# A change to a kernel

A Trainium2 kernel in raw Bass. Each change is traced through the code before it is run; then its result is given, and at the end why.

## The inputs

From the reference program:

~~~python
D_MODEL = 1024
BATCH = 1
SEQ = 512
DEPTH = 2
DEC_BATCH = 8
DEC_SEQ = 1
PAST_LEN = 4096
PAGE_SIZE = 128
N_EVEN = (DEPTH + 1) // 2
N_ODD = DEPTH // 2
D_POOL = D_MODEL // 2
POOL_WINDOWS = (2, 4, 8, 16)
N_POOL_GROUPS = len(POOL_WINDOWS)
POOL_GROUP_DIM = D_POOL // N_POOL_GROUPS
POOL_HIST = max(POOL_WINDOWS) - 1
D_CONV = D_MODEL // 2
CONV_WIDTH = 3
CONV_HIST = CONV_WIDTH - 1
D_IN_EVEN = D_POOL + 3 * D_CONV
D_SGU = D_MODEL
CHUNK = 128
N_SGU_HEADS = 8
SGU_HEAD_DIM = D_SGU // N_SGU_HEADS
N_GROUPS = 4
EXPERTS_PER_GROUP = 4
N_EXPERTS = N_GROUPS * EXPERTS_PER_GROUP
TOP_K = 2
D_EXPERT = 512
EPS = 1e-6
kernel_name = "hybrid_pool_conv_sgu_hmoe_step"
_drawn_inputs = setup_inputs
def setup_inputs(seed: int = 0) -> dict:
    key = jax.random.key(seed)
    ks = jax.random.split(key, 24)
    f32 = jnp.float32
    def nrm(k, shape, scale):
        return jax.random.normal(k, shape, f32) * scale
    return {
        "x_prompt": nrm(ks[0], (BATCH, SEQ, D_MODEL), 1.0),
        "x_sample": nrm(ks[1], (DEC_BATCH, DEC_SEQ, D_MODEL), 1.0),
        "state_pool": nrm(ks[2], (N_EVEN, DEC_BATCH, POOL_HIST, D_POOL), 1.0),
        "state_conv": nrm(ks[3], (N_EVEN, DEC_BATCH, CONV_HIST, D_CONV), 1.0),
        "norm_mix": 1.0 + nrm(ks[4], (DEPTH, D_MODEL), 0.05),
        "w_in_even": nrm(ks[5], (N_EVEN, D_MODEL, D_IN_EVEN), D_MODEL ** -0.5),
        "w_pool": nrm(ks[6], (N_EVEN, N_POOL_GROUPS, POOL_GROUP_DIM, POOL_GROUP_DIM), POOL_GROUP_DIM ** -0.5),
        "pool_scale": 1.0 + nrm(ks[7], (N_EVEN, D_POOL), 0.1),
        "conv_w": nrm(ks[8], (N_EVEN, CONV_WIDTH, D_CONV), CONV_WIDTH ** -0.5),
        "w_out_even": nrm(ks[9], (N_EVEN, D_POOL + D_CONV, D_MODEL), (D_POOL + D_CONV) ** -0.5),
        "w_in_odd": nrm(ks[10], (N_ODD, D_MODEL, 2 * D_SGU), D_MODEL ** -0.5),
        "sgu_norm": 1.0 + nrm(ks[11], (N_ODD, D_SGU), 0.05),
        "w_sgu": nrm(ks[12], (N_ODD, N_SGU_HEADS, CHUNK, CHUNK), CHUNK ** -0.5),
        "b_sgu": 1.0 + nrm(ks[13], (N_ODD, N_SGU_HEADS, CHUNK), 0.1),
        "w_out_odd": nrm(ks[14], (N_ODD, D_SGU, D_MODEL), D_SGU ** -0.5),
        "norm_ffn": 1.0 + nrm(ks[15], (DEPTH, D_MODEL), 0.05),
        "w_router_group": nrm(ks[16], (DEPTH, D_MODEL, N_GROUPS), D_MODEL ** -0.5),
        "b_router_group": nrm(ks[17], (DEPTH, N_GROUPS), 0.01),
        "w_router_expert": nrm(ks[18], (DEPTH, D_MODEL, N_EXPERTS), D_MODEL ** -0.5),
        "b_router_expert": nrm(ks[19], (DEPTH, N_EXPERTS), 0.01),
        "w_gate": nrm(ks[20], (DEPTH, N_EXPERTS, D_MODEL, D_EXPERT), D_MODEL ** -0.5),
        "w_up": nrm(ks[21], (DEPTH, N_EXPERTS, D_MODEL, D_EXPERT), D_MODEL ** -0.5),
        "w_down": nrm(ks[22], (DEPTH, N_EXPERTS, D_EXPERT, D_MODEL), D_EXPERT ** -0.5),
        "norm_final": 1.0 + nrm(ks[23], (D_MODEL,), 0.05),
    }
def setup_inputs(seed=0):
    import zlib
    import numpy as np
    out = dict(_drawn_inputs(seed))
    spreads = {}
    factors = {'b_router_group': 6.733, 'b_router_expert': 4.366}
    for name, (base, spread) in spreads.items():
        noise = np.random.default_rng([zlib.crc32(name.encode()), seed]).standard_normal(out[name].shape)
        drawn = base * np.exp(spread * noise) if base else spread * noise
        out[name] = __import__('jax').numpy.asarray(drawn.astype(out[name].dtype))
    for name, factor in factors.items():
        out[name] = (out[name] * factor).astype(out[name].dtype)
    return out
~~~

## The kernel

This version passes the check below. Parts that the changes do not touch are left out, as marked.

~~~python
from contextlib import ExitStack
import concourse.bass as bass
from concourse import mybir
F32 = mybir.dt.float32
BF16 = mybir.dt.bfloat16
I32 = mybir.dt.int32
U32 = mybir.dt.uint32
ALU = mybir.AluOpType
ACT = mybir.ActivationFunctionType
AX_X = mybir.AxisListType.X
P = 128
D = 1024
SEQ = 512
NS = 8
T = SEQ + NS
PARTS = [(0, 2 * P), (2 * P, T)]
NT = 5
ROWS = [P, P, P, P, NS]
KC = D // P
NG, EPG = 4, 4
NE = NG * EPG
DE = 512
FC = DE // P
PH, CH = 15, 2
# ... lines 25 to 31 stand in the diff
BIG = -3.0e38
def need(eng, sem, count):
    if isinstance(count, int) and count <= 0:
        return
    eng.wait_ge(sem, count)
class Chain:
    def __init__(self, eng, sem):
        self.eng, self.sem, self.n = eng, sem, 0
    def __call__(self, ins):
        self.n += 1
        ins.then_inc(self.sem, 1)
        self.eng.wait_ge(self.sem, self.n)
def trunk(nc, x_prompt, x_sample, state_pool, state_conv, norm_mix, w_in_even, w_pool, pool_scale,
# ... lines 45 to 47 left out
    with ExitStack() as ctx:
        def sb(name, shape, dt=F32):
            return ctx.enter_context(nc.sbuf_tensor(name, shape, dt))
        def sem(name):
# ... lines 52 to 58 stand in the diff
        arena_a = sb("arena_a", [P, 16 * T])
        arena_b = sb("arena_b", [P, KC * T])
        arena_c = sb("arena_c", [P, NT * D])
# ... lines 62 to 66 left out
        pairs_b = sb("pairs_b", [P, NT, NE], BF16)
# ... lines 68 to 72 left out
        wr = sb("wr", [P, 2, KC, NG + NE])
        br = sb("br", [P, 2, NG + NE])
        per_layer = sb("per_layer", [P, 4 * P + 4 * NS * (PH + CH)])
        wpool_sb = per_layer[:, 0:512].rearrange("p (g d) -> p g d", g=4)
# ... lines 77 to 83 stand in the diff
        rs = sb("rs", [P, 5, NT])
        lg = sb("lg", [P, NT, NG + NE])
        lg2 = sb("lg2", [P, NT * 5, 4])
# ... lines 87 to 89 left out
        best = sb("best", [P, 3, NT * 5])
        ex = sb("ex", [P, NT, 2 * NG])
        ex2 = sb("ex2", [P, NT, NG])
# ... lines 93 to 106 stand in the diff
        jidx = sb("jidx", [P, MAX_OVER])
        thr = sb("thr", [P, 4])
        thr2 = sb("thr2", [P, 4])
        valid = sb("valid", [P, NT])
        table_f = sb("table_f", [P, 2 * TABLE + 1])
        table = sb("table", [P, 2 * TABLE + 1], I32)
# ... lines 113 to 123 left out
        xg = [arena_a[:, k * D:(k + 1) * D] for k in range(2)]
        xgT = arena_a[:, 2048:3072].rearrange("p (c s) -> p c s", c=KC)
        act_g = arena_a[:, 3072:3584]
        hid = arena_a[:, 3584:4096]
        hidT = arena_a[:, 4096:4608].rearrange("p (c s) -> p c s", c=FC)
        yg = [arena_a[:, k * D:(k + 1) * D] for k in range(8)]
        hT = arena_b[:, :].rearrange("p (c t) -> p c t", c=KC)
# ... lines 131 to 133 left out
        xs = arena_c[:, :].rearrange("p (j d) -> p j d", j=NT)
# ... lines 135 to 139 left out
        zeros = arena_c[:, 4608:5120]
        ps = ctx.enter_context(nc.psum_tensor("ps", [P, 8, 512], F32))
        def bank2(b):
            return ps[:, b:b + 2, :].rearrange("p b n -> p (b n)")
        ld_x = [sem(f"ld_x{j}") for j in range(NT)]
        ld_vec, ld_hist, ld_ws, ld_small = sem("ld_vec"), sem("ld_hist"), sem("ld_ws"), sem("ld_small")
        ld_g = [sem("ld_gsgu"), sem("ld_bsgu"), sem("ld_gfin")]
        ld_in = [[sem(f"ld_in{l}{q}") for q in range(4)] for l in range(2)]
        ld_out = [[sem(f"ld_out{l}{h}") for h in range(2)] for l in range(2)]
        ld_w = [[[sem(f"ld_w{l}{k}{p}") for p in range(2)] for k in range(3)] for l in range(2)]
        const_step, consts = sem("const_step"), sem("consts")
        dve_step = sem("dve_step")
        tails = sem("tails")
        vec_t, vec_e = sem("vec_t"), sem("vec_e")
        sq_done, rt_done, rc_done, xs_done = sem("sq_done"), sem("rt_done"), sem("rc_done"), sem("xs_done")
        tr_done, ev_d, ev_a = sem("tr_done"), sem("ev_d"), sem("ev_a")
        mm_done, mm_free = sem("mm_done"), sem("mm_free")
        z_done, conv_done, dif_done, yb_done = sem("z_done"), sem("conv_done"), sem("dif_done"), sem("yb_done")
        pool_mm, ya_done = sem("pool_mm"), sem("ya_done")
        ost_t, ost_e = sem("ost_t"), sem("ost_e")
        wo_done, x_upd = sem("wo_done"), sem("x_upd")
        vt_done, v_cp, v_sq, v_rt, vn_done = sem("vt_done"), sem("v_cp"), sem("v_sq"), sem("v_rt"), sem("vn_done")
        mix_mm, mix_done = sem("mix_mm"), sem("mix_done")
# ... lines 163 to 175 stand in the diff
        y_add, results_in = sem("y_add"), sem("results_in")
        fin_done, fin_st = sem("fin_done"), sem("fin_st")
        QUARTERS = [[2, 3, 0, 1], [2, 3, 0, 1]]
# ... lines 179 to 188 left out
        experts = [[expert_view(w, l) for w in (w_gate, w_up, w_down)] for l in range(2)]
        def load_pairs(eng):
            return NE // 2 + eng.value_load(table[0:1, 2 * TABLE:2 * TABLE + 1], min_val=0,
                                            max_val=MAX_OVER // 2)
        def run_blocks(eng, l, body):
            eng.wait_ge(slots_ok, l + 1)
# ... lines 195 to 205 left out
        def small_loads(sp):
            sp.dma_start(raw_hist, state_pool[0].rearrange("b t c -> (b t) c")).then_inc(ld_hist, 16)
            sp.dma_start(raw_chist, state_conv[0].rearrange("b t c -> (b t) c")).then_inc(ld_hist, 16)
            sp.dma_start(raw_ws, w_sgu[0].rearrange("h t s -> t h s")).then_inc(ld_ws, 16)
            sp.dma_start(wpool_sb[:, :, :], w_pool[0].rearrange("g c d -> c g d")).then_inc(ld_small, 16)
            for l in range(2):
                sp.dma_start(wr[:, l, :, 0:NG], w_rg[l].rearrange("(c p) e -> p c e", p=P)).then_inc(ld_small, 16)
                sp.dma_start(wr[:, l, :, NG:], w_re[l].rearrange("(c p) e -> p c e", p=P)).then_inc(ld_small, 16)
            sp.dma_start(br[:, :, 0:NG], b_rg.partition_broadcast(P)).then_inc(ld_small, 16)
            sp.dma_start(br[:, :, NG:], b_re.partition_broadcast(P)).then_inc(ld_small, 16)
# ... lines 216 to 218 left out
        def _(sp):
            xp = x_prompt[0].rearrange("(j p) d -> j p d", p=P)
            for j in range(NT):
                src = xp[j] if j < 4 else x_sample.rearrange("b s d -> (b s) d")
                sp.dma_start(x[0:ROWS[j], j, :], src).then_inc(ld_x[j], 16)
            def projections(l, w_in, w_out):
                for n in range(4):
                    if l == 1:
# ... lines 227 to 232 stand in the diff
                        small_loads(sp)
                for h in range(2):
                    if l == 1:
                        sp.wait_ge(moe[0]["y_mm"], 2 * pairs - 1 + h)
                    sp.dma_start(as_kn(half_buf[h], KC),
                                 w_out[0].rearrange("(c p) n -> p c n", p=P)[:, :, h * 512:(h + 1) * 512]
                                 ).then_inc(ld_out[l][h], 16)
            def load_weights(l, k, par, src):
                sp.dma_start(as_kn(wbuf[k][par], KC if k < 2 else FC), src).then_inc(ld_w[l][k][par], 16)
# ... lines 242 to 253 stand in the diff
                    for par in range(2):
                        b = 2 * i + par
                        e = sp.value_load(table[0:1, bass.ds(b, 1)], min_val=0, max_val=NE - 1)
                        for k, used in enumerate(("h1_mm", "h3_mm", "y_mm")):
                            sp.wait_ge(m[used], b - 1)
                            load_weights(l, k, par, experts[l][k][bass.ds(e, 1)].rearrange(
                                "a p c n -> (a p) c n"))
                return pairs
            projections(0, w_in_even, w_out_even)
# ... lines 263 to 268 stand in the diff
            step(pool.memset(ident[:, :], 0.0))
            step(pool.affine_select(out=ident[:, :], in_=ident[:, :], compare_op=ALU.not_equal, fill=1.0,
                                    base=0, pattern=[[-1, P]], channel_multiplier=1))
            step(pool.memset(ones[:, :], 1.0))
            pool.affine_select(out=before_b[:, :], in_=ones[:, :], compare_op=ALU.is_gt, fill=0.0,
                               base=0, pattern=[[1, P]], channel_multiplier=-1)
            pool.memset(ones_b[:, :], 1.0)
            pool.memset(zero16[:, :], 0.0)
            pool.affine_select(out=upto[:, :], in_=ones[:, :], compare_op=ALU.is_ge, fill=0.0,
                               base=0, pattern=[[1, P]], channel_multiplier=-1)
            flt = dict(allow_small_or_imprecise_dtypes=True)
            pool.memset(eps[:, :], EPS)
            pool.memset(ss[:, :, :], 1.0)
            pool.memset(lg[:, :, :], 0.0)
            pool.iota(pri[:, :], [[-1, 4]], base=4, channel_multiplier=0, **flt)
# ... lines 284 to 289 stand in the diff
            step(pool.affine_select(out=valid[:, NT - 1:NT], in_=ones[:, 0:1], compare_op=ALU.is_gt,
                                    fill=0.0, base=NS, pattern=[[0, 1]], channel_multiplier=-1))
# ... lines 292 to 301 stand in the diff
                m = moe[l]
                if l == 1:
                    pool.dma_start(g_sgu, sgu_norm[0].partition_broadcast(P)).then_inc(ld_g[0], 16)
                    pool.wait_ge(mm_done, 64)
# ... lines 306 to 331 stand in the diff
                    pool.wait_ge(m["y_a"], b)
                    pool.dma_start(yrows[bass.ds((b - 1) * P, P), :], yo[1 - par]
                                   ).then_inc(m["st_y"][1 - par], 16)
# ... lines 335 to 341 left out
                pool.wait_ge(m["ld_x"][0], 16 * pairs + 16)
                pool.sem_inc(results_in, 1)
                pool.wait_ge(results_in, l + 1)
                for j in range(NT):
                    for k in range(2):
                        q = 2 * j + k
                        if q >= 8:
# ... lines 349 to 355 stand in the diff
            def transpose_tile(ph, j, src, first_bank):
                for c in range(KC):
                    last = pe.transpose(ps[:, first_bank + c // 4, (c % 4) * P:(c % 4) * P + ROWS[j]],
                                        src[0:ROWS[j], c * P:(c + 1) * P], ident[0:ROWS[j], 0:ROWS[j]])
                return last
            def normed_tile(ph, j):
                n = NT * ph + j
                pe.wait_ge(xs_done, n + 1)
                need(pe, ev_d, n - 1)
                need(pe, ev_a, n - 1)
                transpose_tile(ph, j, xs[:, j, :], 4 + 2 * (j % 2)).then_inc(tr_done, 1)
            def project_in(l, extra):
                n = 32 * l
                for q in range(4):
                    w = as_kn(quarter_buf[q], KC)
                    pe.wait_ge(ld_in[l][q], 16)
                    for part, (t0, t1) in enumerate(PARTS):
# ... lines 373 to 375 left out
                        for mcol in range(4):
# ... lines 377 to 380 left out
                            last.then_inc(mm_done, 1)
                            n += 1
                            extra(n - 32 * l)
            def project_out(l, ready):
                for h in range(2):
                    pe.wait_ge(ld_out[l][h], 16)
                for j in range(NT):
# ... lines 388 to 395 left out
                    last.then_inc(wo_done, 1)
# ... lines 397 to 421 left out
            def experts_blocks(l):
                m = moe[l]
                def rows_T(b, par):
                    pe.wait_ge(m["ld_x"][par], 16 * (before_x + 1))
# ... lines 426 to 428 left out
                    last.then_inc(m["xT_mm"], 1)
                def up(kind, bank, b, par, i, done):
                    pe.wait_ge(ld_w[l][kind][par], 16 * (before_same(b, par, i) + 1))
# ... lines 432 to 436 left out
                def hidden_T(b):
# ... lines 438 to 441 left out
                    last.then_inc(m["hT_mm"], 1)
                def down(b, par, n):
                    pe.wait_ge(ld_w[l][2][par], 16 * n)
                    need(pe, m["hT_e"], b + 1)
                    need(pe, m["y_d"], b)
                    need(pe, m["y_a"], b)
                    w = as_kn(wbuf[2][par], FC)
                    for k in range(FC):
                        for h in range(2):
# ... lines 451 to 456 stand in the diff
                    nonlocal before_x
                    first = isinstance(b, int) and b == 0
                    pe.wait_ge(m["xT_d"], b + 1)
                    pe.wait_ge(m["xT_a"], b + 1)
                    need(pe, m["silu"], b)
# ... lines 462 to 467 stand in the diff
                        before_x = (b + 1) // 2 if isinstance(b, int) else i
                        rows_T(b + 1, 1 - par)
                    if not first:
                        down(b - 1, 1 - par, (b + 1) // 2 if isinstance(b, int) else i)
# ... lines 472 to 483 left out
            pe.wait_ge(vec_e, 2)
# ... lines 485 to 543 left out
            for j in range(NT):
                pe.wait_ge(vn_done, j + 1)
                need(pe, mix_done, j - 1)
                for h in range(NH):
                    rhs = wsT[:, h, :] if j < 4 else wdiag[:, h, :]
                    last = pe.matmul(ps[:, 4 + 2 * (j % 2) + h // 4, (h % 4) * P:(h % 4) * P + ROWS[j]],
                                     xs[0:ROWS[j], j, h * P:(h + 1) * P], rhs, start=True, stop=True,
                                     skip_group_check=True)
# ... lines 552 to 560 left out
        def _(act):
# ... lines 562 to 573 left out
            def evacuate(ph, j, dst):
                n = NT * ph + j
                row = (0, 2, 1, 3)[ph]
                act.wait_ge(tr_done, n + 1)
                for c in range(4, KC):
                    last = act.activation(dst[:, c, tok(j)],
                                          ps[:, 5 + 2 * (j % 2), (c - 4) * P:(c - 4) * P + ROWS[j]],
                                          ACT.Copy, scale=vecT[:, c, row:row + 1])
                last.then_inc(ev_a, 1)
# ... lines 583 to 601 left out
            def experts_blocks(l):
                m = moe[l]
                row = 2 + l
                def rows_T(b):
# ... lines 606 to 609 left out
                    last.then_inc(m["xT_a"], 1)
                def result(b, par, stored):
                    act.wait_ge(m["y_mm"], b + 1)
                    need(act, m["st_y"][par], 16 * stored)
                    act.copy(yo[par][:, 512:1024], ps[:, 3, :]).then_inc(m["y_a"], 1)
                rows_T_first = True
                def body(b, par, i, last):
# ... lines 617 to 620 left out
                    act.wait_ge(m["h1_mm"], b + 1)
                    need(act, m["hid"], b)
                    act.activation(act_g, ps[:, 0, :], ACT.Silu).then_inc(m["silu"], 1)
                    if not last:
                        act.wait_ge(m["h3_mm"], b + 1)
                        rows_T(b + 1)
                    if not (isinstance(b, int) and b == 0):
                        result(b - 1, 1 - par, (b - 1) // 2 if isinstance(b, int) else i - 1)
                pairs = run_blocks(act, l, body)
                result(2 * pairs - 1, 1, pairs - 1)
            for j in range(NT):
                act.wait_ge(ld_x[j], 16)
# ... lines 633 to 641 stand in the diff
                    act.wait_ge(ost_t, 1)
                    act.copy(ost_z, ps[0:CH + NS, 4, :]).then_inc(ost_e, 1)
                    act.wait_ge(ost_t, 2)
                    act.copy(ost_u, ps[0:PH + NS, 5, :]).then_inc(ost_e, 1)
                    act.wait_ge(ost_e, 2)
                    act.dma_start(conv_p[0, 0], ost_z[0:CH, :]).then_inc(out_st, 16)
                    act.dma_start(conv_s[0, :, CH - 1, :], ost_z[CH:CH + NS, :]).then_inc(out_st, 16)
                    act.dma_start(pool_p[0, 0], ost_u[0:PH, :]).then_inc(out_st, 16)
                    act.dma_start(pool_s[0, :, PH - 1, :], ost_u[PH:PH + NS, :]).then_inc(out_st, 16)
# ... lines 651 to 656 left out
                else:
# ... lines 658 to 661 left out
                    act.dma_start(v_p[0, 0], xs[:, 3, :]).then_inc(out_st, 16)
                    act.dma_start(v_s[0].rearrange("b s d -> (b s) d"), xs[0:NS, 4, :]).then_inc(out_st, 16)
                ph = 2 * l + 1
# ... lines 665 to 669 left out
                evacuate(ph, NT - 1, rT)
                exponentials(l)
                experts_blocks(l)
                if l == 0:
# ... lines 674 to 681 stand in the diff
                act.activation(junk[r, :], x[r, j, :], ACT.Square, accum_out=ss[r, 4, j:j + 1]).then_inc(v_sq, 1)
# ... lines 683 to 696 stand in the diff
            def scale_rows(ph, j):
                n = NT * ph + j
                r = slice(0, ROWS[j])
                dve.wait_ge(rt_done, n + 1)
                dve.reciprocal(rs[r, ph, j:j + 1], rt[r, ph, j:j + 1]).then_inc(rc_done, 1)
                dve.wait_ge(rc_done, n + 1)
                dve.tensor_scalar(xs[r, j, :], x[r, j, :], rs[r, ph, j:j + 1], None, ALU.mult
                                  ).then_inc(xs_done, 1)
            def gain(row, n):
                return vecT[:, 0:4, row:row + 1].to_broadcast([P, 4, n])
            def evacuate(ph, j, dst):
                n = NT * ph + j
                row = (0, 2, 1, 3)[ph]
                dve.wait_ge(tr_done, n + 1)
                src = ps[:, 4 + 2 * (j % 2), :].rearrange("p (c t) -> p c t", c=4)[:, :, 0:ROWS[j]]
                dve.tensor_tensor(dst[:, 0:4, tok(j)], src, gain(row, ROWS[j]), ALU.mult).then_inc(ev_d, 1)
            def bc(ap, shape):
                return ap.to_broadcast(shape)
            def first_best(src, top, onehot):
                s = [P, 5 * NT, 4]
                step(dve.tensor_reduce(top, src, AX_X, ALU.max))
                step(dve.tensor_tensor(eq[:, :, :], src, bc(top.unsqueeze(2), s), ALU.is_equal))
# ... lines 719 to 724 stand in the diff
                first_best(lg[:, :, :].rearrange("p t (a j) -> p (t a) j", j=4), best[:, 0, :], flat[0])
                step(dve.tensor_tensor(goh[:, :, :], oh[:, 0, :, 0, :],
                                       bc(valid[:, :].unsqueeze(2), [P, NT, NG]), ALU.mult))
# ... lines 728 to 731 left out
                for k in range(2):
                    step(dve.tensor_tensor(sel[:, k, :, :].rearrange("p t (g j) -> p t g j", g=NG),
                                           bc(goh[:, :, :].unsqueeze(3), s16), oh[:, k, :, 1:5, :], ALU.mult))
                dve.tensor_tensor(pairs_b[:, :, :], sel[:, 0, :, :], sel[:, 1, :, :], ALU.add).then_inc(rank_in, 1)
                tops = [best[:, k, :].rearrange("p (t a) -> p t a", t=NT) for k in range(2)]
                step(dve.tensor_tensor(ex[:, :, 0:NG], lg[:, :, 0:NG], bc(tops[0][:, :, 0:1], [P, NT, NG]),
# ... lines 738 to 757 stand in the diff
                step(dve.tensor_reduce(ov, th, AX_X, ALU.add))
                step(dve.tensor_tensor_scan(ocs, ov, zero16[:, :], 0.0, ALU.add, ALU.add))
                step(dve.tensor_tensor(oex, ocs, ov, ALU.subtract))
                sO = [P, MAX_OVER, NE]
                jb = bc(jidx[:, :].unsqueeze(2), sO)
                step(dve.tensor_tensor(over[:, :, :], bc(oex.unsqueeze(1), sO), jb, ALU.is_le))
                step(dve.tensor_tensor(over2[:, :, :], bc(ocs.unsqueeze(1), sO), jb, ALU.is_gt))
# ... lines 765 to 794 stand in the diff
                step(dve.reciprocal(top, total))
                step(dve.tensor_tensor(ex2[:, :, :], ex[:, :, NG:], goh[:, :, :], ALU.mult))
                step(dve.tensor_reduce(e2, ex2[:, :, :], AX_X, ALU.add))
                step(dve.tensor_scalar(both, e2, 1.0, None, ALU.add))
# ... lines 799 to 801 left out
            def experts_blocks(l):
                m = moe[l]
                def rows_T(b):
                    need(dve, m["xT_mm"], b + 1)
                    src = ps[:, 5, :].rearrange("p (c s) -> p c s", c=4)
                    dve.tensor_tensor(xgT[:, 0:4, :], src, gain(2 + l, P), ALU.mult).then_inc(m["xT_d"], 1)
                def hidden_T(b):
                    dve.wait_ge(m["hT_mm"], b + 1)
                    need(dve, m["y_mm"], b)
                    dve.tensor_copy(hidT.rearrange("p c s -> p (c s)"), ps[:, 4, :]).then_inc(m["hT_e"], 1)
                def result(b, par, stored):
                    dve.wait_ge(m["y_mm"], b + 1)
                    need(dve, m["st_y"][par], 16 * stored)
                    dve.tensor_copy(yo[par][:, 0:512], ps[:, 2, :]).then_inc(m["y_d"], 1)
                started = False
                def body(b, par, i, last):
                    nonlocal started
                    first = isinstance(b, int) and b == 0
# ... lines 820 to 824 left out
                    dve.wait_ge(m["silu"], b + 1)
                    dve.wait_ge(m["h3_mm"], b + 1)
                    need(dve, m["hT_mm"], b)
# ... lines 828 to 835 stand in the diff
            def combine(l, j):
                r = slice(0, ROWS[j])
                dve.wait_ge(ld_y[l][j], 32)
                for k in range(2):
# ... lines 840 to 842 left out
                    dve.scalar_tensor_tensor(out=x[r, j, :], in0=yg[(2 * j + k) % 8][r, :],
                                             scalar=gates[r, k, j:j + 1], in1=x[r, j, :],
                                             op0=ALU.mult, op1=ALU.add).then_inc(y_add, 1)
            def add_projection(l, j):
                r = slice(0, ROWS[j])
                dve.wait_ge(wo_done, NT * l + j + 1)
                dve.tensor_tensor(x[r, j, :], x[r, j, :], bank2(2 * (j % 2))[r, :], ALU.add).then_inc(x_upd, 1)
            def logits(l, j):
                r = slice(0, ROWS[j])
                dve.wait_ge(lg_mm, NT * l + j + 1)
                dve.tensor_tensor(lg[r, j, :], ps[r, (4, 6)[j % 2], 0:NG + NE], br[r, l, :], ALU.add
                                  ).then_inc(lg_done, 1)
            def after_projection(l):
# ... lines 856 to 867 stand in the diff
                dve.wait_ge(lg_done, NT * (l + 1))
                route(l)
            dve.wait_ge(consts, 1)
            dve.wait_ge(vec_t, 1)
            dve.tensor_copy(vecT[:, 0:4, :].rearrange("p c v -> p (c v)"), ps[:, 0, 0:4 * NV]).then_inc(vec_e, 1)
            dve.tensor_copy(vecT[:, 4:KC, 0:5],
                            ps[:, 0, 4 * NV:KC * NV].rearrange("p (c v) -> p c v", v=NV)[:, :, 0:5]
                            ).then_inc(vec_e, 1)
            for j in range(NT):
                dve.wait_ge(ld_x[j], 16)
                scale_rows(0, j)
                if j >= 1:
                    if j == 1:
                        dve.wait_ge(vec_e, 2)
# ... lines 882 to 885 left out
            dve.tensor_copy(chistT.rearrange("p g b t -> p (g b t)"),
                            ps[:, 5, 0:4 * NS * CH]).then_inc(vec_e, 1)
            dve.wait_ge(vec_t, 3)
            dve.tensor_tensor(wsT[:, :, :], ps[:, 6:8, :].rearrange("p b (h t) -> p (b h) t", h=4),
                              bc(upto[:, :].unsqueeze(1), [P, NH, P]), ALU.mult).then_inc(vec_e, 1)
# ... lines 891 to 901 left out
            for g in range(4):
                dve.wait_ge(mm_free, 12 + g + 1)
                z, acc = pT[:, 12 + g, :], pT[:, 8 + g, :]
                dve.tensor_tensor(z, acc, z, ALU.mult).then_inc(z_done, 1)
# ... lines 906 to 913 left out
            for g, win in enumerate(WINDOWS):
# ... lines 915 to 929 left out
                step(dve.tensor_tensor(hs2[:, g, :], hs[:, g, :], u[:, SEQ:T], ALU.add))
                dve.scalar_tensor_tensor(out=dif[:, g, SEQ:T], in0=hs2[:, g, :], scalar=1.0 / win,
                                         in1=u[:, SEQ:T], op0=ALU.mult, op1=ALU.subtract).then_inc(dif_done, 1)
            for g in range(4):
# ... lines 934 to 949 stand in the diff
                dve.tensor_copy(xs[r, j, :], bank2(4 + 2 * (j % 2))[r, :]).then_inc(v_cp, 1)
            dve.wait_ge(v_rt, 1)
            step(dve.reciprocal(rs[:, 4, :], rt[:, 4, :]))
            dve.wait_ge(ld_g[0], 16)
            for j in range(NT):
                r = slice(0, ROWS[j])
                dve.scalar_tensor_tensor(out=xs[r, j, :], in0=xs[r, j, :], scalar=rs[r, 4, j:j + 1],
                                         in1=g_sgu[r, :], op0=ALU.mult, op1=ALU.mult).then_inc(vn_done, 1)
            dve.wait_ge(ld_g[1], 16)
            dve.wait_ge(mm_free, 64)
            for j in range(NT):
# ... lines 961 to 967 left out
                dve.tensor_tensor(pT[:, 0:8, tok(j)], pT[:, 0:8, tok(j)], mx, ALU.mult).then_inc(mix_done, 1)
            dve.wait_ge(out_st, 16 * 6)
# ... lines 970 to 1005 left out
~~~

## The check

Each version is built for the chip and then run in the instruction-level simulator with its race detector on. The run must end, and the outputs must be finite and agree with the reference within bounds. A version can fail by a data race, a semaphore race, a deadlock, NaN or inf, wrong values, a read of memory that it has not written, or a refusal by the build. The simulator fills memory that was never written with NaN and refuses most reads of bytes that still belong to an earlier tile. The race detector takes semaphore waits and drains, with what follows from them, as order. Queue order serves between TensorE's matmuls and transposes, except in the row-tile case below; on another engine it does not order a compute instruction's write after an earlier compute instruction's read, whatever the distance. It also counts as data races, when nothing orders them, two engines on one PSUM bank and 32-partition quadrant, reads included; two matmuls from different row tiles of one tiling mode into one bank and quadrant; and two Pool instructions in which different Q7 cores both read or both write the same 16 partitions, the cores being counted from each operand's start partition. A wait on an engine's compute instruction covers its earlier compute instructions. Most reads of SBUF or PSUM bytes last written under another tensor's name are refused, padding included.

## Change 1, to the kernel above

~~~diff
--- before.py
+++ after.py
@@ -25,7 +25,6 @@
 WINDOWS = (2, 4, 8, 16)
 NH = 8
 EPS = 1e-6
-PAIRS = 2 * T
 MAX_OVER = 8
 MAX_BLOCKS = NE + MAX_OVER
 TABLE = MAX_BLOCKS + 2
@@ -52,7 +51,7 @@
             return ctx.enter_context(nc.semaphore(name))
         def dram(name, shape):
             return nc.dram_tensor(name, shape, F32, kind="Internal").ap()
-        xrows = dram("xrows", (PAIRS + P, D))
+        xrows = dram("xrows", (T, D))
         yrows = dram("yrows", (MAX_BLOCKS * P, D))
         wbuf = [[sb(f"wbuf_{k}{p}", [P, 4096]) for p in range(2)] for k in ("gate", "up", "down")]
         x = sb("x", [P, NT, D])
@@ -77,7 +76,6 @@
         histT = per_layer[:, 512:992].rearrange("p (g b t) -> p g b t", g=4, b=NS)
         chistT = per_layer[:, 992:1056].rearrange("p (g b t) -> p g b t", g=4, b=NS)
         g_sgu = per_layer[:, 0:D]
-        junk = sb("junk", [P, D], BF16)
         eps = sb("eps", [P, 1])
         ss = sb("ss", [P, 5, NT])
         rt = sb("rt", [P, 5, NT])
@@ -93,14 +91,21 @@
         r1 = sb("r1", [P, 5, NT])
         sel = sb("sel", [P, 2, NT, NE])
         prod = sb("prod", [P, 2, NT, NE])
-        rows = sb("rows", [P, 2, NT, NE])
-        c16 = sb("c16", [P, 8, NE])
+        rows = sb("rows", [P, NT, NE])
+        rank1 = sb("rank1", [P, NT, NE])
+        count1 = sb("count1", [P, P])
+        tok_id = sb("tok_id", [P, NT, 2], BF16)
+        onehot = sb("onehot", [P, 2, NT, P], BF16)
+        junk = onehot[:, :, :, :].rearrange("p a j s -> p (a j s)")[:, 0:D]
+        ids_f = sb("ids_f", [P, 2])
+        ids = sb("ids", [P, 2], U32)
+        c16 = sb("c16", [P, 5, NE])
         zero16 = sb("zero16", [P, NE])
-        over = sb("over", [P, MAX_OVER, NE])
+        over = prod[:, :, :, :].rearrange("p k t e -> p (k t) e")[:, 0:MAX_OVER, :]
         over2 = sb("over2", [P, MAX_OVER, NE])
         o8 = sb("o8", [P, 4, MAX_OVER])
-        slots_f = sb("slots_f", [P, 4, NT])
-        slots = sb("slots", [P, 4, NT], U32)
+        slots_f = sb("slots_f", [P, 2, NT])
+        slots = sb("slots", [P, 2, NT], U32)
         gates = sb("gates", [P, 2, NT])
         pri = sb("pri", [P, 4])
         eidx = sb("eidx", [P, NE])
@@ -163,13 +168,13 @@
         out_st, state_st = sem("out_st"), sem("state_st")
         lg_mm, lg_done = sem("lg_mm"), sem("lg_done")
         ex_in, ex_out = sem("ex_in"), sem("ex_out")
-        rank_in, rank_mm, xslots_ok, slots_ok = (
-            sem("rank_in"), sem("rank_mm"), sem("xslots_ok"), sem("slots_ok"))
+        rank_in, rank_mm, slots_ok, xs_st = sem("rank_in"), sem("rank_mm"), sem("slots_ok"), sem("xs_st")
         moe = []
         for l in range(2):
             moe.append({k: sem(f"m{l}_{k}") for k in (
-                "scat", "xT_mm", "xT_d", "xT_a", "h1_mm", "silu", "h3_mm", "hid", "hT_mm", "hT_e",
+                "onehot", "id_mm", "ids_f", "ids", "xT_mm", "xT_d", "xT_a", "h1_mm", "silu", "h3_mm", "hid", "hT_mm", "hT_e",
                 "y_mm", "y_d", "y_a")})
+            moe[l]["turn"] = sem(f"m{l}_turn")
             moe[l]["ld_x"] = [sem(f"m{l}_ld_x{p}") for p in range(2)]
             moe[l]["st_y"] = [sem(f"m{l}_st_y{p}") for p in range(2)]
         ld_y = [[sem(f"ld_y{l}{j}") for j in range(NT)] for l in range(2)]
@@ -227,6 +232,9 @@
                         m = moe[0]
                         last = [2 * pairs - 1, 2 * pairs - 1, 2 * pairs, 2 * pairs][n]
                         sp.wait_ge((m["h1_mm"], m["h3_mm"])[n % 2], last)
+                        if n == 2:
+                            for j in range(NT):
+                                sp.wait_ge(ld_y[0][j], 32)
                     sp.dma_start(as_kn(quarter_buf[n], KC), in_cols(w_in, QUARTERS[l][n])
                                  ).then_inc(ld_in[l][n], 16)
                     if l == 0 and n == 0:
@@ -242,12 +250,16 @@
             def experts_of(l):
                 m = moe[l]
                 for par in range(2):
-                    for k in range(3):
-                        if k < 2:
-                            sp.wait_ge(mm_done, 32 * l + 8 * (2 * par + k) + 8)
-                        else:
-                            sp.wait_ge(wo_done, NT * (l + 1))
+                    for k in range(2):
+                        sp.wait_ge(mm_done, 32 * l + 8 * (2 * par + k) + 8)
                         load_weights(l, k, par, experts[l][k][par])
+                for j in range(NT):
+                    sp.wait_ge(xs_done, NT * (2 * l + 1) + j + 1)
+                    sp.dma_start(xrows[j * P:j * P + ROWS[j], :], xs[0:ROWS[j], j, :]).then_inc(xs_st, 16)
+                sp.wait_ge(wo_done, NT * (l + 1))
+                sp.wait_ge(m["ld_x"][1], 16)
+                for par in range(2):
+                    load_weights(l, 2, par, experts[l][2][par])
                 sp.wait_ge(slots_ok, l + 1)
                 pairs = load_pairs(sp)
                 with sp.Fori(1, pairs) as i:
@@ -263,6 +275,14 @@
             pairs = experts_of(0)
             projections(1, w_in_odd, w_out_odd)
             experts_of(1)
+            yp = y_prompt[0].rearrange("(j p) d -> j p d", p=P)
+            for j in range(NT):
+                sp.wait_ge(fin_done, j + 1)
+                dst = yp[j] if j < 4 else y_sample.rearrange("b s d -> (b s) d")
+                sp.dma_start(dst, x[0:ROWS[j], j, :]).then_inc(fin_st, 16)
+            sp.wait_ge(fin_st, 16 * NT)
+            sp.wait_ge(out_st, 16 * 6)
+            sp.wait_ge(state_st, 32)
         @block.gpsimd
         def _(pool):
             step = Chain(pool, const_step)
@@ -284,6 +304,9 @@
             pool.iota(eidx[:, :], [[1, NE]], base=0, channel_multiplier=0, **flt)
             pool.iota(jidx[:, :], [[1, MAX_OVER]], base=0, channel_multiplier=0, **flt)
             pool.iota(thr[:, :], [[P, 4]], base=P, channel_multiplier=0, **flt)
+            pool.iota(count1[:, :], [[1, P]], base=1, channel_multiplier=0, **flt)
+            pool.iota(tok_id[:, :, 0], [[0, NT]], base=0, channel_multiplier=1, **flt)
+            pool.iota(tok_id[:, :, 1], [[P, NT]], base=0, channel_multiplier=0, **flt)
             pool.iota(thr2[:, :], [[2, 4]], base=0, channel_multiplier=0, **flt)
             pool.memset(valid[:, :], 1.0)
             step(pool.memset(table_f[:, :], 0.0))
@@ -292,10 +315,9 @@
             pool.sem_inc(consts, 1)
             pool.wait_ge(tr_done, NT)
             step(pool.memset(zeros, 0.0))
-            for rows0, n in [(xrows[PAIRS:PAIRS + P, :], 1), (yrows[NE * P:, :], MAX_OVER)]:
-                for k in range(n):
-                    pool.dma_start(rows0[k * P:(k + 1) * P, :].rearrange("p (h d) -> p h d", h=2),
-                                   zeros.unsqueeze(1).to_broadcast([P, 2, 512])).then_inc(tails, 16)
+            for k in range(NE, MAX_BLOCKS):
+                pool.dma_start(yrows[k * P:(k + 1) * P, :].rearrange("p (h d) -> p h d", h=2),
+                               zeros.unsqueeze(1).to_broadcast([P, 2, 512])).then_inc(tails, 16)
             pool.dma_start(pool_s[0, :, 0:PH - 1, :], state_pool[0, :, 1:PH, :]).then_inc(state_st, 16)
             pool.dma_start(conv_s[0, :, 0:1, :], state_conv[0, :, 1:2, :]).then_inc(state_st, 16)
             for l in range(2):
@@ -306,26 +328,23 @@
                     pool.dma_start(arena_b[:, 0:1024],
                                    b_sgu[0].rearrange("h t -> (h t)").partition_broadcast(P)
                                    ).then_inc(ld_g[1], 16)
-                pool.wait_ge(xslots_ok, l + 1)
-                for j in range(NT):
-                    for k in range(2):
-                        pool.indirect_dma_start(
-                            out=xrows[:, :],
-                            out_offset=bass.IndirectOffsetOnAxis(ap=slots[0:ROWS[j], k, j:j + 1], axis=0),
-                            in_=xs[0:ROWS[j], j, :], in_offset=None).then_inc(m["scat"], 16)
-                pool.wait_ge(m["scat"], 16 * 2 * NT)
+                def gather_rows(b, par):
+                    pool.wait_ge(m["ids"], b + 1)
+                    if not isinstance(b, int):
+                        pool.sem_inc(m["turn"], 1)
+                    pool.indirect_dma_start(
+                        out=xg[par], out_offset=None, in_=xrows[:, :],
+                        in_offset=bass.IndirectOffsetOnAxis(ap=ids[:, par:par + 1], axis=0)
+                    ).then_inc(m["ld_x"][par], 16)
+                pool.wait_ge(xs_st, 16 * NT * (l + 1))
+                gather_rows(0, 0)
+                gather_rows(1, 1)
                 if l == 1:
                     pool.dma_start(g_fin, norm_final.partition_broadcast(P)).then_inc(ld_g[2], 16)
-                def load_rows(b, par):
-                    r = pool.value_load(table[0:1, bass.ds(TABLE + b, 1)], min_val=0, max_val=PAIRS)
-                    pool.dma_start(xg[par], xrows[bass.ds(r, P), :]).then_inc(m["ld_x"][par], 16)
-                pool.wait_ge(slots_ok, l + 1)
-                load_rows(0, 0)
-                load_rows(1, 1)
                 def body(b, par, i, last):
                     if not last:
                         pool.wait_ge(m["xT_mm"], b + 1)
-                        load_rows(b + 2, par)
+                        gather_rows(b + 2, par)
                     if isinstance(b, int) and b == 0:
                         return
                     pool.wait_ge(m["y_d"], b)
@@ -349,7 +368,7 @@
                             pool.wait_ge(y_add, 2 * NT * l + q - 7)
                         pool.indirect_dma_start(
                             out=yg[q % 8][0:ROWS[j], :], out_offset=None, in_=yrows[:, :],
-                            in_offset=bass.IndirectOffsetOnAxis(ap=slots[0:ROWS[j], 2 + k, j:j + 1],
+                            in_offset=bass.IndirectOffsetOnAxis(ap=slots[0:ROWS[j], k, j:j + 1],
                                                                 axis=0)).then_inc(ld_y[l][j], 16)
         @block.tensor
         def _(pe):
@@ -451,6 +470,15 @@
                             last = pe.matmul(ps[:, 2 + h, :], hidT[:, k, :], w[:, k, h * 512:(h + 1) * 512],
                                              start=(k == 0), stop=(k == FC - 1))
                     last.then_inc(m["y_mm"], 1)
+                def numbers(b, par):
+                    pe.wait_ge(m["onehot"], b + 1)
+                    need(pe, m["ids"], b - 1)
+                    for j in range(NT):
+                        last = pe.matmul(ps[:, 7, 4 * par:4 * par + 2], onehot[:, par, j, :], tok_id[:, j, :],
+                                         start=(j == 0), stop=(j == NT - 1), skip_group_check=True)
+                    last.then_inc(m["id_mm"], 1)
+                numbers(0, 0)
+                numbers(1, 1)
                 before_x = 0
                 rows_T(0, 0)
                 def body(b, par, i, last):
@@ -462,6 +490,8 @@
                     up(0, 0, b, par, i, "h1_mm")
                     if not first:
                         hidden_T(b - 1)
+                    if not last:
+                        numbers(b + 2, par)
                     need(pe, m["hid"], b)
                     up(1, 1, b, par, i, "h3_mm")
                     if not last:
@@ -633,9 +663,11 @@
                 if j == 0:
                     act.wait_ge(consts, 1)
                 root(0, j, x[0:ROWS[j], j, :])
-            act.wait_ge(vec_e, 2)
-            for j in range(NT):
-                evacuate(0, j, hT)
+                if j == 1:
+                    act.wait_ge(vec_e, 2)
+                if j >= 1:
+                    evacuate(0, j - 1, hT)
+            evacuate(0, NT - 1, hT)
             for l in range(2):
                 take_projection(l, ACT.Copy if l == 0 else ACT.Gelu_apprx_tanh)
                 if l == 0:
@@ -674,8 +706,9 @@
                     for j in range(NT):
                         act.wait_ge(y_add, 2 * (j + 1))
                         root(2, j, x[0:ROWS[j], j, :])
-                    for j in range(NT):
-                        evacuate(2, j, hT)
+                        if j >= 1:
+                            evacuate(2, j - 1, hT)
+                    evacuate(2, NT - 1, hT)
             for j in range(NT):
                 r = slice(0, ROWS[j])
                 act.wait_ge(y_add, 2 * NT + 2 * (j + 1))
@@ -683,14 +716,6 @@
                 act.wait_ge(v_sq, NT + j + 1)
                 act.activation(rt[r, 4, j:j + 1], ss[r, 4, j:j + 1], ACT.Sqrt, bias=eps[r, :], scale=1.0 / D
                                ).then_inc(v_rt, 1)
-            yp = y_prompt[0].rearrange("(j p) d -> j p d", p=P)
-            for j in range(NT):
-                act.wait_ge(fin_done, j + 1)
-                dst = yp[j] if j < 4 else y_sample.rearrange("b s d -> (b s) d")
-                act.dma_start(dst, x[0:ROWS[j], j, :]).then_inc(fin_st, 16)
-            act.wait_ge(fin_st, 16 * NT)
-            act.wait_ge(out_st, 16 * 6)
-            act.wait_ge(state_st, 32)
         @block.vector
         def _(dve):
             step = Chain(dve, dve_step)
@@ -719,6 +744,25 @@
                 step(dve.tensor_tensor(eq[:, :, :], eq[:, :, :], bc(pri[:, :].unsqueeze(1), s), ALU.mult))
                 step(dve.tensor_reduce(best[:, 2, :], eq[:, :, :], AX_X, ALU.max))
                 step(dve.tensor_tensor(onehot, eq[:, :, :], bc(best[:, 2, :].unsqueeze(2), s), ALU.is_equal))
+            def one_hot(l, b, par, e=None):
+                m = moe[l]
+                need(dve, m["id_mm"], b - 1)
+                s = [P, NT, P]
+                if e is None:
+                    e, first = b, 0.0
+                else:
+                    first = table_f[:, bass.ds(TABLE + b, 1)]
+                dve.scalar_tensor_tensor(out=onehot[:, par, :, :], in0=bc(rank1[:, :, bass.ds(e, 1)], s),
+                                         scalar=first, in1=bc(count1[:, :].unsqueeze(1), s),
+                                         op0=ALU.subtract, op1=ALU.is_equal).then_inc(m["onehot"], 1)
+            def token_numbers(l, b, par):
+                m = moe[l]
+                dve.wait_ge(m["id_mm"], b + 1)
+                need(dve, m["xT_mm"], b - 1)
+                dve.tensor_reduce(ids_f[:, par:par + 1], ps[:, 7, 4 * par:4 * par + 2], AX_X, ALU.add
+                                  ).then_inc(m["ids_f"], 1)
+                dve.wait_ge(m["ids_f"], b + 1)
+                dve.tensor_copy(ids[:, par:par + 1], ids_f[:, par:par + 1]).then_inc(m["ids"], 1)
             def route(l):
                 s16 = [P, NT, NG, EPG]
                 flat = [oh[:, k, :, :, :].rearrange("p t a j -> p (t a) j") for k in range(2)]
@@ -738,20 +782,19 @@
                                        ALU.subtract))
                 dve.tensor_tensor(ex[:, :, NG:], tops[1][:, :, 1:5], tops[0][:, :, 1:5], ALU.subtract
                                   ).then_inc(ex_in, 1)
-                csum, xoff, ov, ocs, oex, big, dlt, xo2 = (c16[:, k, :] for k in range(8))
+                ov, ocs, oex, big, dlt = (c16[:, k, :] for k in range(5))
                 dve.wait_ge(rank_mm, l + 1)
                 cnt = ps[:, 5, 0:NE]
                 rank = ps[:, 4, 0:NT * NE].rearrange("p (t e) -> p t e", t=NT)
                 sE = [P, NT, NE]
                 s2 = [P, 2, NT, NE]
-                step(dve.tensor_tensor_scan(csum, cnt, zero16[:, :], 0.0, ALU.add, ALU.add))
-                step(dve.tensor_tensor(xoff, csum, cnt, ALU.subtract))
-                step(dve.tensor_tensor(rows[:, 0, :, :], rank, bc(xoff.unsqueeze(1), sE), ALU.add))
-                step(dve.tensor_tensor(prod[:, :, :, :], sel[:, :, :, :], bc(rows[:, 0, :, :].unsqueeze(1), s2),
-                                       ALU.mult))
-                step(dve.tensor_reduce(slots_f[:, 0:2, :], prod[:, :, :, :], AX_X, ALU.add))
-                dve.tensor_copy(slots[:, 0:2, :], slots_f[:, 0:2, :]).then_inc(xslots_ok, 1)
-                dve.wait_ge(xslots_ok, l + 1)
+                step(dve.scalar_tensor_tensor(out=rank1[:, :, :], in0=rank, scalar=1.0, in1=pairs_b[:, :, :],
+                                              op0=ALU.add, op1=ALU.mult))
+                one_hot(l, 0, 0)
+                one_hot(l, 1, 1)
+                token_numbers(l, 0, 0)
+                token_numbers(l, 1, 1)
+                one_hot(l, 2, 0)
                 th = over[:, 0:4, :].rearrange("p a e -> p (a e)").rearrange("p (e a) -> p e a", e=NE)
                 step(dve.tensor_tensor(th, bc(cnt.unsqueeze(2), [P, NE, 4]),
                                        bc(thr[:, :].unsqueeze(1), [P, NE, 4]), ALU.is_gt))
@@ -765,30 +808,29 @@
                 step(dve.tensor_tensor(over[:, :, :], over[:, :, :], over2[:, :, :], ALU.mult))
                 step(dve.tensor_tensor(over2[:, :, :], over[:, :, :], bc(eidx[:, :].unsqueeze(1), sO), ALU.mult))
                 step(dve.tensor_reduce(table_f[:, NE:NE + MAX_OVER], over2[:, :, :], AX_X, ALU.add))
-                step(dve.scalar_tensor_tensor(out=xo2, in0=oex, scalar=-float(P), in1=xoff,
-                                              op0=ALU.mult, op1=ALU.add))
-                step(dve.tensor_tensor(over2[:, :, :], over[:, :, :], bc(xo2.unsqueeze(1), sO), ALU.mult))
+                step(dve.tensor_tensor(over2[:, :, :], over[:, :, :], bc(oex.unsqueeze(1), sO), ALU.mult))
                 step(dve.tensor_reduce(o8[:, 0, :], over2[:, :, :], AX_X, ALU.add))
                 step(dve.tensor_reduce(o8[:, 1, :], over[:, :, :], AX_X, ALU.add))
-                step(dve.tensor_scalar(o8[:, 2, :], jidx[:, :], 1.0, float(P), ALU.add, ALU.mult))
-                step(dve.tensor_tensor(o8[:, 3, :], o8[:, 1, :], o8[:, 2, :], ALU.mult))
-                step(dve.tensor_tensor(table_f[:, TABLE + NE:TABLE + MAX_BLOCKS], o8[:, 0, :], o8[:, 3, :], ALU.add))
-                step(dve.tensor_copy(table_f[:, 0:NE], eidx[:, :]))
-                step(dve.tensor_copy(table_f[:, TABLE:TABLE + NE], xoff))
+                step(dve.scalar_tensor_tensor(out=o8[:, 2, :], in0=jidx[:, :], scalar=1.0, in1=o8[:, 1, :],
+                                              op0=ALU.add, op1=ALU.mult))
+                step(dve.tensor_tensor(o8[:, 3, :], o8[:, 2, :], o8[:, 0, :], ALU.subtract))
+                step(dve.tensor_scalar(table_f[:, TABLE + NE:TABLE + MAX_BLOCKS], o8[:, 3, :], float(P), None,
+                                       ALU.mult))
                 step(dve.tensor_tensor(o8[:, 0, 0:4], bc(ocs[:, NE - 1:NE], [P, 4]), thr2[:, :], ALU.is_gt))
                 step(dve.tensor_reduce(table_f[:, 2 * TABLE:], o8[:, 0, 0:4], AX_X, ALU.add))
+                step(dve.tensor_copy(table_f[:, 0:NE], eidx[:, :]))
                 step(dve.tensor_copy(table[:, :], table_f[:, :]))
                 step(dve.tensor_scalar(big, oex, float(NE - 1), float(P), ALU.add, ALU.mult))
                 step(dve.scalar_tensor_tensor(out=dlt, in0=eidx[:, :], scalar=float(P), in1=big,
                                               op0=ALU.mult, op1=ALU.subtract))
-                yr = rows[:, 1, :, :]
+                yr = rows[:, :, :]
                 step(dve.tensor_scalar(yr, rank, float(P), None, ALU.is_lt))
                 step(dve.tensor_tensor(yr, yr, bc(dlt.unsqueeze(1), sE), ALU.mult))
                 step(dve.tensor_tensor(yr, rank, yr, ALU.add))
                 step(dve.tensor_tensor(yr, yr, bc(big.unsqueeze(1), sE), ALU.add))
                 step(dve.tensor_tensor(prod[:, :, :, :], sel[:, :, :, :], bc(yr.unsqueeze(1), s2), ALU.mult))
-                step(dve.tensor_reduce(slots_f[:, 2:4, :], prod[:, :, :, :], AX_X, ALU.add))
-                dve.tensor_copy(slots[:, 2:4, :], slots_f[:, 2:4, :]).then_inc(slots_ok, 1)
+                step(dve.tensor_reduce(slots_f[:, :, :], prod[:, :, :, :], AX_X, ALU.add))
+                dve.tensor_copy(slots[:, :, :], slots_f[:, :, :]).then_inc(slots_ok, 1)
                 dve.wait_ge(ex_out, l + 1)
                 total, top, e2, both, share = (r1[:, k, :] for k in range(5))
                 step(dve.tensor_reduce(total, ex[:, :, 0:NG], AX_X, ALU.add))
@@ -828,8 +870,12 @@
                     dve.tensor_tensor(hid, act_g, ps[:, 1, :], ALU.mult).then_inc(m["hid"], 1)
                     if not last:
                         rows_T(b + 1)
+                        token_numbers(l, b + 2, par)
                     if not first:
                         result(b - 1, 1 - par, (b - 1) // 2 if isinstance(b, int) else i - 1)
+                    if not last:
+                        e = dve.value_load(table[0:1, bass.ds(b + 3, 1)], min_val=0, max_val=NE - 1)
+                        one_hot(l, b + 3, 1 - par, e)
                 pairs = run_blocks(dve, l, body)
                 hidden_T(2 * pairs - 1)
                 result(2 * pairs - 1, 1, pairs - 1)
@@ -856,12 +902,11 @@
                 ph = 2 * l + 1
                 for j in range(NT):
                     add_projection(l, j)
+                    scale_rows(ph, j)
                     if j >= 1:
-                        scale_rows(ph, j - 1)
                         evacuate(ph, j - 1, rT)
                     if j >= 2:
                         logits(l, j - 2)
-                scale_rows(ph, NT - 1)
                 evacuate(ph, NT - 1, rT)
                 logits(l, NT - 2)
                 logits(l, NT - 1)
@@ -934,16 +979,18 @@
                 dve.wait_ge(mm_free, 28 + g + 1)
                 dve.tensor_tensor(pT[:, 4 + g, :], pT[:, 4 + g, :], pT[:, 8 + g, :], ALU.mult).then_inc(yb_done, 1)
             dve.wait_ge(out_st, 16 * 4)
-            dve.wait_ge(tails, 16 * (1 + MAX_OVER))
+            dve.wait_ge(tails, 16 * MAX_OVER)
             after_projection(0)
             experts_blocks(0)
             for j in range(NT):
                 combine(0, j)
                 if j >= 1:
                     scale_rows(2, j - 1)
+                if j >= 2:
+                    evacuate(2, j - 2, hT)
             scale_rows(2, NT - 1)
-            for j in range(NT):
-                evacuate(2, j, hT)
+            evacuate(2, NT - 2, hT)
+            evacuate(2, NT - 1, hT)
             for j in range(NT):
                 r = slice(0, ROWS[j])
                 dve.wait_ge(vt_done, j + 1)
~~~

### Trace

1. The hunks in order, without judgement.
- `PAIRS` goes; `xrows` shrinks from `PAIRS + P` rows to `T` = 520 rows.
- `junk` becomes a view of the new `onehot`; `over` becomes a view of `prod`; `rank1`, `count1`, `tok_id`, `ids_f`, `ids` are new; `rows`, `c16`, `slots_f`, `slots` shrink.
- Semaphores: `xslots_ok` and `scat` go; `xs_st`, `onehot`, `id_mm`, `ids_f`, `ids`, `turn` arrive.
- SP: `ld_y` waits before quarter 2 of layer 1; `xs` is stored to `xrows`; down weights load later; the final output stores arrive.
- Pool: three iotas; tails cover only the 8 extra `yrows` blocks; indirect gathers by `ids` replace the scatters and row loads.
- PE: `numbers` multiplies one-hots by `tok_id` into PSUM bank 7, columns `4*par` to `4*par+1`.
- ACT: evacuations interleave with roots; the output stores leave.
- DVE: `one_hot` and `token_numbers` are added, the table arithmetic is changed, `scale_rows` and `evacuate` are moved, and the tails wait becomes 16 * 8.

2. Are the one-hot numbers right? `rank1` is (rank + 1) times `pairs_b`, so an unselected token has 0. `count1` runs 1 to 128. For block b < 16 `first` is 0.0 and slot s matches the token of rank s. For an extra block j the table holds 128 * ((j + 1) * o1 - o0), where o1 is 1 and o0 is `oex` if the block is used, hence 128 * (j + 1 - oex), the right offset. Rows 8 to 127 of tile 4 are masked by `valid` through `goh`, `sel` and `pairs_b`, so token numbers above 519 are never selected. An empty slot sums to 0 and gathers row 0, inside `xrows`. `tok_id` in BF16 holds 0 to 127 and 0, 128, 256, 384, 512, all exact. The values hold.

3. Do the table indices stay inside? `ld_x[0]` is awaited at `16 * pairs + 16`, so the non-last trips reach b = 2 * pairs - 2 and gather block 2 * pairs. `one_hot` goes to b + 3 = 2 * pairs + 1, at most 25 for 12 pairs. `TABLE` is 26; index `TABLE + 25` = 51 lies below 52, where the pair count sits. Entries 24 and 25 are zero from the Pool memset. In bounds.

4. Do the aliases collide? `over` is last read for `o8[:, 1, :]`, and `prod` is written later; every instruction between is chained by `step`. `junk` covers columns 0 to 1023 of `onehot`. The ACT square for phase 2 waits on `y_add`, a DVE increment after the expert loop, by which time DVE had waited for the last `id_mm`. DVE's layer-1 `one_hot` follows `scale_rows`, which waits on `rt_done` from a later ACT instruction. Ordered.

5. Are the new constants ordered? The three iotas precede the `step(pool.memset(table_f...))` and the later `step` before `pool.sem_inc(consts, 1)`. DVE waits `consts`, and PE reads `tok_id` only behind DVE's `onehot` increment. Closed.

6. Can the loop's bank-7 traffic race? PE writes bank 7 in `numbers(b + 2, par)` and DVE reads bank 7 in `token_numbers`. Middle trip b = 4: PE runs `numbers(6, 0)` after `onehot` >= 7 and `ids` >= 5. The seventh one-hot is `one_hot(6)`, issued by DVE at the end of its body 3, after `token_numbers(5)` of the same body. `token_numbers` waits `ids_f` behind its PSUM read, so the read is complete before that one-hot. `token_numbers(6)` waits `id_mm` >= 7, and the next write, `numbers(7)`, needs `one_hot(7)`, which follows `token_numbers(6)` on DVE. For b = 0, `numbers(2, 0)` needs `onehot` >= 3, and in `route` `one_hot(l, 2, 0)` follows `token_numbers(l, 1, 1)`. The loop alternates writes and reads properly.

7. Does the same hold for the first two blocks? DVE in `route` issues, in order, `one_hot(l, 0, 0)`, `one_hot(l, 1, 1)`, `token_numbers(l, 0, 0)`, `token_numbers(l, 1, 1)`. PE issues `numbers(0, 0)` and `numbers(1, 1)` back to back.
- `numbers(0, 0)`: waits `onehot` >= 1, `need(pe, m["ids"], -1)` is skipped; five matmuls into `ps[:, 7, 0:2]`, `id_mm` = 1.
- `numbers(1, 1)`: waits `onehot` >= 2, and `need(pe, m["ids"], 0)` is skipped because the count is not positive; five matmuls into `ps[:, 7, 4:6]`, `id_mm` = 2.
- `token_numbers(0)`: `dve.wait_ge(m["id_mm"], 1)`, then `need(dve, m["xT_mm"], -1)` is skipped, then a `tensor_reduce` of `ps[:, 7, 0:2]`.

The second one-hot precedes the first read on DVE, so `onehot` = 2 says nothing about that read. `id_mm` >= 1 says nothing about the second group of matmuls. Neither `ids` nor any other semaphore stands between them.

8. Could separate columns save it? Both groups lie in bank 7 on all 128 partitions, since each output spans `ps[:, 7, ...]`. The Trainium skill's PSUM page states that TensorE writing and VectorE reading one bank in the same quadrant collide even on disjoint columns, and that guarding must go by bank and quadrant. The pair in step 7 is exactly that, unordered. It is likely to overlap in time too: when `one_hot(1)` completes it releases the five matmuls, while DVE's next work is the read of block 0.

9. Is there an earlier hang? SP stores `xs` after `xs_done`, before its waits on `wo_done` and `ld_x[1]`. The gathers need `xs_st` and `ids`; `ids` comes from routing, which needs no down weights. `ld_x[1]` therefore reaches 16 without the load that waits on it. The moved `scale_rows(ph, j)` waits on `rt_done` for tile j, whose ACT lines are left out. No printed line closes a cycle.

10. Remaining places. `xs_st` totals 80 per layer, matching `16 * NT * (l + 1)`. Tails total 8 * 16, matching the new wait. The SP output stores wait `fin_done`, and the last waits moved with them. The `xg` buffer is refilled only after `xT_mm` of its earlier block. These close.

11. Forecast: the values, bounds and counts appear right, and the steady loop orders bank 7 through the following one-hot. The prologue lacks that order: PE's `numbers(1, 1)` writes bank 7 while DVE's `token_numbers(0)` may read it, in each layer and on every build. The race detector should report a PSUM bank conflict in layer 0's routing.

Verdict before the run: it fails with a data race (chance of passing: 7 in 100).

### Result

The version failed with a data race.

~~~text
PsumBankConflict: PSUM bank conflict (core 0): PE WRITE(ps) and the earlier DVE READ(ps) both use PSUM bank 4, partitions 0-31, and nothing orders them: the earlier instruction is DVE instruction #135 and engine PE is only synchronized with DVE instructions through #133.
Prior Instruction I-3569 : DVE TensorTensor wait:S[lg_mm]>=1 out=[dt.float32@lg_set:[[100, 128], [1, 20]]] in=[dt.float32@ps_set+2048:[[4096, 128], [1, 20]], dt.float32@br_set:[[40, 128], [1, 20]]] op=AluOpType.add  update:S[lg_done]++1
Current Instruction I-1171 :  PE Matmult wait:S[ev_a]>=6 out=[dt.float32@ps_set+2048:[[4096, 128], [1, 128]]] in=[dt.float32@ident_set:[[128, 128], [1, 128]], dt.float32@arena_c_set+2048:[[5120, 128], [1, 128]]] start_tensor_calc=True stop_tensor_calc=True is_transpose=True tile_size=(128, 128) tile_position=(0, 0) 
~~~

## Trying a fix

DVE instruction #135 waits `lg_mm` >= 1: it is `logits(0, 0)`, reading bank 4. The PE transpose waiting `ev_a` >= 6 is `normed_tile(1, 2)`, with n = 7. Formerly `xs_done` >= 8 came from `scale_rows(1, 2)` after `logits(0, 0)`. The moved `scale_rows(ph, j)` now precedes `evacuate(1, 1)` and those logits, so that wait misses the read, and `ev_d` >= 6 is older. PE must wait `lg_done`, which keeps DVE's early scaling. Two like losses are mended: step 7's bank 7 pair, by waiting `ids` >= b; and bank 5, where the first gather no longer waits for the end of routing, so `rows_T(0, 0)`, likely writing banks 5 and 6, can meet the `cnt` read. That read belongs before the first one-hot.

~~~diff
--- before.py
+++ after.py
@@ -381,4 +381,6 @@
                 n = NT * ph + j
                 pe.wait_ge(xs_done, n + 1)
+                if ph % 2 == 1 and j >= 2:
+                    pe.wait_ge(lg_done, NT * (ph // 2) + j - 1)
                 need(pe, ev_d, n - 1)
                 need(pe, ev_a, n - 1)
@@ -473,5 +475,5 @@
                 def numbers(b, par):
                     pe.wait_ge(m["onehot"], b + 1)
-                    need(pe, m["ids"], b - 1)
+                    need(pe, m["ids"], b)
                     for j in range(NT):
                         last = pe.matmul(ps[:, 7, 4 * par:4 * par + 2], onehot[:, par, j, :], tok_id[:, j, :],
@@ -791,4 +793,7 @@
                 step(dve.scalar_tensor_tensor(out=rank1[:, :, :], in0=rank, scalar=1.0, in1=pairs_b[:, :, :],
                                               op0=ALU.add, op1=ALU.mult))
+                th = over[:, 0:4, :].rearrange("p a e -> p (a e)").rearrange("p (e a) -> p e a", e=NE)
+                step(dve.tensor_tensor(th, bc(cnt.unsqueeze(2), [P, NE, 4]),
+                                       bc(thr[:, :].unsqueeze(1), [P, NE, 4]), ALU.is_gt))
                 one_hot(l, 0, 0)
                 one_hot(l, 1, 1)
@@ -796,7 +801,4 @@
                 token_numbers(l, 1, 1)
                 one_hot(l, 2, 0)
-                th = over[:, 0:4, :].rearrange("p a e -> p (a e)").rearrange("p (e a) -> p e a", e=NE)
-                step(dve.tensor_tensor(th, bc(cnt.unsqueeze(2), [P, NE, 4]),
-                                       bc(thr[:, :].unsqueeze(1), [P, NE, 4]), ALU.is_gt))
                 step(dve.tensor_reduce(ov, th, AX_X, ALU.add))
                 step(dve.tensor_tensor_scan(ocs, ov, zero16[:, :], 0.0, ALU.add, ALU.add))
~~~

Tile j's transpose now follows the logits read of tile j - 2, every later `numbers` group follows the previous bank 7 read, and `cnt` is consumed before `ids` can release a gather. The new `lg_done` wait could deadlock only if PE's logits matmul of tile j - 2 came after that transpose; the old `xs_done` order makes this unlikely. A further lost order behind left-out lines is the main remaining risk, smaller than the chance of passing. Chance of passing: 70 in 100.

The patched version passed the check.

The run confirms that the reported bank 4 conflict is gone and that the three mends together pass; none was tested alone, and the patched version was not run on a chip. The `lg_done` wait cures the fault. It gives up the overlap of a tile's transpose with the logits read two tiles back; running those logits before `scale_rows(ph, j)` would also serve. The bank 5 mend rests partly on left-out lines of `rows_T`. The bank 7 pair is not a lost order, as "Two like losses" has it: change 1 brought in both its write and its read.

## Why change 1 failed

A wait on a compute instruction's increment covers the compute that engine issued up to that increment, with what that engine had itself waited for, and not what it issues later, and PSUM is guarded by bank and quadrant. Before the change DVE scaled a tile only after the logits read two tiles back, so the wait for the scaled rows protected the bank as well.

A chip would be harmed when the two overlap: by the Trainium skill's PSUM page such a pair raises a collision with wrong reads, and the transpose overwrites the logit columns. Not run on a chip.

The trace in hindsight. The verdict, a data race, was right, but by another cause than the one reported. Steps 7 and 8 decided it on bank 7, while the run stopped earlier, on bank 4, before routing. Step 11 is false where it forecast "a PSUM bank conflict in layer 0's routing"; the reported pair is a normed-tile transpose and a logits add. Step 9 examined the moved `scale_rows(ph, j)` only for a hang, resting partly on left-out ACT lines, and no step asked which later DVE reads its earlier `xs_done` had stopped covering.

The bank 7 doubt in step 7 stands in the failing version: `need(pe, m["ids"], 0)` is skipped. No run reported that pair. The patched version lacks it, since `need(pe, m["ids"], b)` makes `numbers(1, 1)` wait until the first block's numbers are read.

Nor did any step ask what the removed `slots_ok` wait before the first row load had protected, such as the `cnt` read in bank 5. No run reported that pair either.

To carry over. When an instruction that increments a semaphore is moved earlier on its engine, list the reads and writes it used to follow, and check that each conflicting access behind that semaphore, for PSUM by bank and quadrant, is still ordered after them by this wait or another.
